# A change to a kernel

A Trainium2 kernel in raw Bass. Each change is traced through the code before it is run; then its result is given, and at the end why.

## The inputs

From the reference program:

~~~python
D_MODEL = 1024
BATCH = 1
SEQ = 256
DEPTH = 1
DEC_BATCH = 8
DEC_SEQ = 8
PAST_LEN = 2048
PAGE_SIZE = 128
S5_WIDTH = D_MODEL // 2
S5_GROUP = 16
S5_NGROUPS = S5_WIDTH // S5_GROUP
S5_STATE = 64
RWKV_WIDTH = D_MODEL - S5_WIDTH
RWKV_HEAD = 64
RWKV_HEADS = RWKV_WIDTH // RWKV_HEAD
RWKV_IN = 4 * RWKV_WIDTH
IN_WIDTH = S5_WIDTH + RWKV_IN
MIX_WIDTH = S5_WIDTH + RWKV_WIDTH
LORA_DECAY = 64
LORA_AAA = 64
LORA_GATE = 128
DECAY_SCALE = 0.6065306597
N_MEM = 256
MEM_HEADS = 4
MEM_HEAD_DIM = D_MODEL // MEM_HEADS
MEM_SCALE = MEM_HEAD_DIM ** -0.5
N_EXPERTS = 32
TOP_K = 4
D_FF = D_MODEL
SWIGLU_LIMIT = 7.0
SWIGLU_ALPHA = 1.702
MOE_BLOCK = 128
RMS_EPS = 1e-5
GN_EPS = 64e-5
kernel_name = "hymba_s5_rwkv7_memxattn_moe_step"
~~~

The reference program's inputs, by name, type and shape:

~~~text
x_prompt: float32 [1, 256, 1024]
x_sample: float32 [8, 8, 1024]
mem_prompt: float32 [1, 256, 1024]
state_s5_re: float32 [1, 8, 32, 64]
state_s5_im: float32 [1, 8, 32, 64]
state_rwkv_shift: float32 [1, 8, 2048]
state_rwkv_wkv: float32 [1, 8, 8, 64, 64]
cache_mem_k: float32 [1, 8, 256, 4, 256]
cache_mem_v: float32 [1, 8, 256, 4, 256]
norm_mix_g: float32 [1, 1024]
w_in: float32 [1, 1024, 2560]
s5_lambda_re: float32 [1, 32, 64]
s5_lambda_im: float32 [1, 32, 64]
s5_log_dt: float32 [1, 32]
s5_b_re: float32 [1, 32, 64, 16]
s5_b_im: float32 [1, 32, 64, 16]
s5_c_re: float32 [1, 32, 16, 64]
s5_c_im: float32 [1, 32, 16, 64]
s5_d: float32 [1, 512]
s5_glu_w: float32 [1, 512, 512]
s5_glu_b: float32 [1, 512]
rwkv_mu: float32 [1, 6, 512]
rwkv_w0: float32 [1, 512]
rwkv_w1: float32 [1, 512, 64]
rwkv_w2: float32 [1, 64, 512]
rwkv_a0: float32 [1, 512]
rwkv_a1: float32 [1, 512, 64]
rwkv_a2: float32 [1, 64, 512]
rwkv_g1: float32 [1, 512, 128]
rwkv_g2: float32 [1, 128, 512]
rwkv_k_k: float32 [1, 512]
rwkv_k_a: float32 [1, 512]
rwkv_r_k: float32 [1, 8, 64]
rwkv_ln_w: float32 [1, 512]
rwkv_ln_b: float32 [1, 512]
w_out: float32 [1, 1024, 1024]
norm_ca_g: float32 [1, 1024]
norm_mem_g: float32 [1, 1024]
w_cq: float32 [1, 1024, 1024]
w_mem_kv: float32 [1, 1024, 2048]
w_co: float32 [1, 1024, 1024]
norm_ffn_g: float32 [1, 1024]
router_w: float32 [1, 1024, 32]
router_b: float32 [1, 32]
ex_w_gu: float32 [1, 32, 1024, 2048]
ex_b_gu: float32 [1, 32, 2048]
ex_w_down: float32 [1, 32, 1024, 1024]
ex_b_down: float32 [1, 32, 1024]
norm_final_g: float32 [1024]
~~~

## The kernel

This version passes the check below. Parts that the changes do not touch are left out, as marked.

~~~python
from contextlib import ExitStack
import numpy as np
import concourse.bass as bass
from concourse import mybir
F32 = mybir.dt.float32
U32 = mybir.dt.uint32
I32 = mybir.dt.int32
ALU = mybir.AluOpType
ACT = mybir.ActivationFunctionType
AX = mybir.AxisListType
P = 128
D = 1024
KT = D // P
TP, NB, TS = 256, 8, 8
T = TP + NB * TS
NM = 256
W5 = 512
CT = W5 // P
GC, NS = 16, 64
BL = 8
NBL = T // BL
PBL = TP // BL
PAIRS = 4
HN = 64
# ... lines 25 to 45 left out
for _name, _n in (("ident", 128), ("ones", 128), ("iota", 128), ("earlier", 128), ("sign", 1), ("ident64", 64), ("onerow", 64),
                  ("headones", 128), ("level", 6 * 64), ("strict", 128), ("incl", 128), ("seqmask", 8), ("carry", T), ("window", T)):
# ... lines 48 to 59 left out
EARLY = 3
PRE = (["in"] * 10 + ["memk"] * 4 + ["glu"] + ["memv"] * 4 + ["out"] * 4 + ["cq"] * 4
# ... lines 62 to 65 left out
def _slots():
    order = [c % EARLY for c in range(MIXER_CHUNKS)]
    free = [s for s in range(EARLY + 1, SLOTS)] + [EARLY] + [order[-EARLY + i] for i in range(EARLY)]
# ... lines 69 to 88 left out
M0 = EARLY * CHUNK
LATE = M0 + CHUNK
ROW = CT * T
RW = [LATE + ROW * i for i in range(12)]
# ... lines 93 to 95 left out
MK, MV, MEMT = (_keep.take(2048) for _ in range(3))
WORK = _keep.at
_w = Regions(WORK)
N1, UWIN, FO, EO, S5O, PWO, UT = (_w.take(n) for n in (KT * T, 8 * T, 1024, 1024, NS5P, 448, CT * (T + 7)))
X0T, YL, KKO, MIX, PEND, SHIFT = (_w.take(n) for n in (T, T, 256, KT * T, 48, 144))
RW += [N1 + ROW * i for i in range(8)]
CAO = RW[10]
# ... lines 103 to 119 left out
YB, HOME_LOAD, GFIN = HOME, 8, HG
assert _w.at <= RX and HTOK >= SMWO + SMW["router_w"][1] and BIAS >= MEMT
LOAD_AT = [EXTRA_AT[EXTRA.index(n)] if c is None else CHUNK * min(EXPERT_SLOT[c:c + 2]) for n, c in enumerate(LOAD_CHUNKS)]
assert all(c is None or abs(EXPERT_SLOT[c] - EXPERT_SLOT[c + 1]) == 1 for c in LOAD_CHUNKS)
assert SCAN + 1024 <= SLOTS * CHUNK and RW[19] + ROW <= X0T and _w.at <= TOTAL
# ... lines 125 to 139 stand in the diff
    yield from [f"t{a}{i}" for i in TILES4 for a in "bvka"]
    yield from [f"g{a}{i}" for i in GRAM_ORDER for a in "bk"]
    yield from [f"y0_{i}" for i in TILES4]
    for lv in range(1, 6):
        for i in TILES4:
# ... lines 145 to 161 left out
def job_names():
    yield from ["pa_x", "u0", "ss_x", "u1", "u2", "u3"]
    for kind, n in MIX_ORDER:
        if kind == "par":
            yield from [f"er{n}", f"ei{n}", f"kk{n}"]
        elif kind == "in":
            yield n
        elif kind == "memsum":
            yield "pa_m"
        elif kind == "memtotal":
            yield "ss_m"
        elif kind == "blk":
# ... lines 174 to 176 left out
        elif kind == "lora_up":
            yield from ["lw", "la", "lg"]
        elif kind == "lora_down":
            yield from [f"{a}{i}" for a in ("dw", "da", "dg") for i in TILES4]
        elif kind == "memk":
            yield f"mk{n}"
        elif kind == "knorm":
            yield from [f"kn{i}" for i in TILES4]
        elif kind == "glu":
# ... lines 186 to 225 left out
        elif name in ROUTER_BANKS:
            bank = ROUTER_BANKS[name]
        elif name in RWKV_JOBS:
# ... lines 229 to 241 left out
def build(nc, a, o):
    with ExitStack() as ctx:
        BIG = ctx.enter_context(nc.sbuf_tensor("big", [P, TOTAL], F32))
        ps = [ctx.enter_context(nc.psum_tensor(f"bank{i}", [P, 512], F32)) for i in range(8)]
        u_dram = nc.dram_tensor("u_windows", [W5 + 1, T], F32)
        sems = {}
        def S(name):
            if name not in sems:
                sems[name] = ctx.enter_context(nc.semaphore(name))
            return sems[name]
# ... lines 252 to 256 left out
        def view(at, *shape, lo=0, hi=P):
            n = int(np.prod(shape))
            v = BIG[lo:hi, at:at + n]
            names = "abcd"[:len(shape)]
            if len(shape) == 1:
                return v
            return v.rearrange(f"p ({' '.join(names)}) -> p {' '.join(names)}", **dict(zip(names, shape)))
        def con(name, lo=0, hi=P):
            at, n = CON[name]
            return BIG[lo:hi, CONO + at:CONO + at + n]
# ... lines 267 to 273 left out
        def over(ap, axis, n):
            v = ap.unsqueeze(axis)
            shape = list(v.shape)
            shape[axis] = n
            return v.to_broadcast(shape)
# ... lines 279 to 299 left out
        memT = view(MEMT, KT, NM)
        m0 = view(M0, CT, NB, HN)
        mkT, mv = view(MK, KT, NM), view(MV, 2, D)
        mix = view(MIX, KT, T)
        uT = view(UT, CT, T + 7)
        uwins = [view(at, 8, T) for at in (UWIN, RW[8])]
        F_r, F_i = (view(FO + 512 * i, PAIRS, P) for i in range(2))
        E_r, E_i = (view(EO + 512 * i, PAIRS, P) for i in range(2))
        ca_r, ca_i = (view(CAO + 1024 * i, PAIRS, BL, 32) for i in range(2))
        pw_r, pw_i = (view(PWO + 144 * i, BL + 1, 16) for i in range(2))
        x0 = view(X0T, 2, PAIRS, NBL)
# ... lines 311 to 317 stand in the diff
        PRJ_ORDER = ("r", "k", "v", "z")
        hidden = {nm: view(RW[8] + i * T, T) for i, nm in enumerate(("dw", "da", "dg"))}
        cbd_r, cbd_i = s5p("cr", 16, 32), s5p("ci", 16, 32)
        xes = [view(SCAN + 320 * i, 2, PAIRS, NBL) for i in range(2)]
        w1, w2 = (view(SCAN + 768 + 64 * i, 2, PAIRS, NB) for i in range(2))
        turn_r, turn_i, rho = view(MV + 1024, PBL, 16), view(MV + 1536, PBL, 16), view(SCAN + 240, 16)
        fade = view(MK + 1536, 16, PBL)
        turned, sums = (view(CAO + 2048 + 256 * i, 2, PAIRS, PBL) for i in range(2))
        cc_r, cc_i = view(RX, 16, GC), view(YL, 16, GC)
        yl = [mix[:, CT + 1 + ct % 3, :] for ct in range(CT)]
# ... lines 328 to 330 left out
        ar = view(RW[10], CT, NC, 2, CH)
# ... lines 332 to 335 left out
        M = view(RW[16], PC, CT, HN)
        um, vm = (view(at, 2, NB // 2 * HN) for at in (RW[0], RW[17]))
        own, seq4 = view(RW[8] + 512, CT, 2, HN), view(RW[8] + 1024, NB // 2)
# ... lines 339 to 365 left out
        prob, sprob = view(PROB, MH, 2, NM), view(SPROB, 2, NM)
# ... lines 367 to 409 left out
        def _(sp):
# ... lines 411 to 413 left out
            sp.dma_start(view(VECO, NVEC), a["vecs"]).then_inc(S("vecs_in"), 16)
            for c in range(NPRE):
                if c == 1:
                    sp.dma_start(view(S5O, NS5P), a["s5p"]).then_inc(S("s5p_in"), 16)
                if c == EARLY:
# ... lines 419 to 425 stand in the diff
                    if SLOT[c] == EARLY:
                        sp.wait_ge(S("wkv_stored"), 16)
                if PREV[c] is not None:
                    computed(sp, LAST_JOB[PREV[c]])
                sp.dma_start(view(SLOT[c] * CHUNK, CHUNK), a["dense"][c]).then_inc(ring_full[SLOT[c]], 16)
# ... lines 431 to 436 left out
            def load(n, e, odd, first=False):
                j, one = n // 2, e * 2 + n % 2
                src = a["w_gu"][one, j * 2 * P:(j + 1) * 2 * P, :].rearrange("(p i) n -> p (i n)", i=2) if j < 4 else \
# ... lines 440 to 445 left out
                sp.dma_start(view(to, 2 * CHUNK), src).then_inc(full, 16)
            def last_loads(it, e, odd, last=False):
                for n in range(8, 12):
# ... lines 449 to 453 left out
                    load(n, e, odd)
            def first_last_loads():
                for n in range(HOME_LOAD + 1, 12):
                    if n % 2:
                        sp.wait_ge(S("load_used"), (n - HOME_LOAD - 1) // 2 + 1)
                    load(n, 0, 0, first=True)
            for n, c in enumerate(LOAD_CHUNKS):
                if n == EXTRA[0]:
# ... lines 462 to 464 left out
                    sp.dma_start(rbias, bass.AP(a["router_b"].tensor, 0, [[0, P], [1, NE]])).then_inc(S("rbias_in"), 16)
# ... lines 466 to 470 left out
                load(n, 0, 0, first=True)
# ... lines 472 to 474 left out
            load(HOME_LOAD, 0, 0, first=True)
# ... lines 476 to 478 left out
            def second_pair():
                for n in range(8):
# ... lines 481 to 488 left out
                    load(n, 1, 1)
                last_loads(1, 1, 1)
            def load_pair(it, e, odd, last=False):
                for n in range(8):
# ... lines 493 to 500 left out
                    load(n, e, odd)
# ... lines 502 to 519 left out
            sp.dma_start(gfin, bass.AP(g, 0, [[0, P], [1, D]])).then_inc(S("gfin_in"), 16)
            for n, h in enumerate((slice(0, CAP), slice(CAP, P))):
                sp.dma_start(gfin2[h, :], bass.AP(g, n * 512, [[0, CAP], [1, 512]])).then_inc(S("gfin_in"), 16)
# ... lines 523 to 534 left out
        def _(pe):
# ... lines 536 to 548 left out
            def partial_sums(job, src, n, ones, ready):
                b = start_job(job)
                for k in range(KT):
                    pe.wait_ge(S(ready), k + 1)
                    last = mm(b[32 * (k % 4):32 * (k % 4) + 32, 0:n], ones[:, 0:32], src[:, k, :], start=(k < 4), stop=(k >= 4))
# ... lines 554 to 558 left out
            def dense(job, w, src, n, kt=KT):
                b = start_job(job)
                for k in range(kt):
                    last = mm(b[:, 0:n], w[:, k, :], src[:, k, :], start=(k == 0), stop=(k == kt - 1))
                end_job(last, job)
            def dense_stream(first, i, job, src, n):
                dense(job, chunk(first + i // 2, 2, KT, P)[:, i % 2], src, n)
            ones, ident, headones = con("ones"), con("ident"), con("headones")
            pe.wait_ge(S("first_ones"), 1)
            partial_sums("pa_x", xsq, T, first_ones, "xsq")
# ... lines 569 to 577 left out
            def s5_params(ct):
                pe.wait_ge(S("s5_f"), ct + 1)
                for nm, src in (("er", F_r), ("ei", F_i)):
                    b = start_job(f"{nm}{ct}")
                    for q in range(PAIRS):
                        last = nc.tensor.transpose(b[:, q * P:(q + 1) * P], src[:, q, :], ident)
                    end_job(last, f"{nm}{ct}")
                b = start_job(f"kk{ct}")
                for q in range(PAIRS):
                    mm(b[:, 32 * q:32 * q + 32], F_r[:, q, :], cbd_r[:, PAIRS * ct + q, :], start=True, stop=False)
# ... lines 588 to 594 stand in the diff
                for q in range(PAIRS):
                    for g in range(2):
                        for ri, e in ((0, E_r), (1, E_i)):
                            at = (ri * PAIRS + q) * NBL
                            last = mm(b[64 * g:64 * g + 64, at:at + NBL], e[:, q, 64 * g:64 * g + 64],
                                      uwin[:, 2 * q + g, BL - 1::BL], start=True, stop=True)
                end_job(last, f"ve{ct}")
                stored(pe, f"kk{ct}")
                b = start_job(f"loc{ct}")
                for g in range(2):
                    for q in range(PAIRS):
                        last = mm(b[32 * q:32 * q + 32, 0:T], kkz[:, 2 * q + g, :], uwin[:, 2 * q + g, :],
                                  start=(g == 0), stop=(g == 1))
                end_job(last, f"loc{ct}")
            def s5_out(ct):
# ... lines 610 to 612 left out
                for j in range(BL):
                    for ri, c in ((0, ca_r), (1, ca_i)):
                        for q in range(PAIRS):
                            last = mm(b[32 * q:32 * q + 32, j * NBL:(j + 1) * NBL], c[:, q, BL - 1 - j, :], x0[:, ri, q, :],
                                      start=(ri == 0), stop=(ri == 1))
                end_job(last, f"st{ct}")
            def mem_k(i):
                pe.wait_ge(S("nmem"), KT)
                dense_stream(FIRST["memk"], i, f"mk{i}", memT, NM)
            def fill(job, k):
                b = start_job(job) if k == 0 else ps[JOB[job][0]]
                if job.startswith("mk"):
                    n = int(job[2])
                    ins = mm(b[:, 0:NM], chunk(FIRST["memk"] + n // 2, 2, KT, P)[:, n % 2, k, :], memT[:, k, :],
# ... lines 627 to 633 left out
            def lora_up():
                pe.wait_ge(S("smw_in"), 16)
                pe.wait_ge(S("z_mixed"), 12)
                for job, w, n, src in (("lw", smw("w1", CT, 64), 64, R[4]), ("la", smw("a1", CT, 64), 64, R[5]),
                                       ("lg", smw("g1", CT, P), P, R[6])):
                    b = start_job(job)
                    for k in range(CT):
                        last = mm(b[0:n, 0:T], w[:, k, :], src[:, k, :], start=(k == 0), stop=(k == CT - 1))
                    end_job(last, job)
            def lora_down():
# ... lines 644 to 648 left out
            def head_sums(nm, src, ready=None, each=0):
                for i in TILES4:
# ... lines 651 to 653 left out
                    end_job(mm(b[:, 0:T], headones, src[:, i, :], start=True, stop=True), f"{nm}{i}")
            for kind, n in MIX_ORDER:
                if kind == "in":
                    dense_stream(FIRST["in"] + 2 + 2 * IN_ORDER.index(n[0]), int(n[1]), n, n1, T)
                elif kind == "memsum":
                    pe.wait_ge(S("consts_in"), 16)
                    partial_sums("pa_m", memsq, NM, ones, "memsq")
                elif kind == "memtotal":
                    total_sums("ss_m", "pa_m", rm, ones)
                elif kind == "par":
                    s5_params(n)
                elif kind == "blk":
# ... lines 666 to 668 left out
                elif kind == "lora_up":
                    lora_up()
                elif kind == "lora_down":
                    lora_down()
                elif kind == "memk":
                    mem_k(n)
                elif kind == "knorm":
                    head_sums("kn", R[6], "kk_squares")
                elif kind == "glu":
                    pe.wait_ge(S("s5_gelu"), CT)
                    w = chunk(FIRST["glu"], CT, CT, P)
                    for i in TILES4:
                        dense(f"gl{i}", w[:, i], mix, T, kt=CT)
# ... lines 682 to 684 left out
            for i in TILES4:
                for nm, src in (("b", Rc[6]), ("v", Rc[2]), ("k", Rc[7]), ("a", ar[:, :, :, 0, :])):
                    b = start_job(f"t{nm}{i}")
                    for c in range(NC):
                        for _, h in halves:
                            last = mm(b[h, c * CH:(c + 1) * CH], src[h, i, c, :], con("ident64")[h, :], start=True, stop=True)
                    end_job(last, f"t{nm}{i}")
            for i in GRAM_ORDER:
                for nm, src in (("b", Rc[6]), ("k", Rc[7])):
                    b = start_job(f"g{nm}{i}")
                    for n in range(4):
                        t, c = (i, n) if i < 4 else (n, PC)
                        for _, h in halves:
                            last = mm(b[h, n * P:(n + 1) * P], src[h, t, c, :],
                                      ar[h, t, c, :, :].rearrange("p a b -> p (a b)"), start=True, stop=True)
                    end_job(last, f"g{nm}{i}")
            for i in TILES4:
                pe.wait_ge(S("a_level"), i + 1)
                b = start_job(f"y0_{i}")
                for c in range(NC):
                    for _, h in halves:
                        last = mm(b[h, c * CH:(c + 1) * CH], al[h, i, c, :], con("ident64")[h, :], start=True, stop=True)
# ... lines 707 to 776 left out
            for i in TILES4:
                pe.wait_ge(S("u_sample"), 1)
                b = start_job(f"ys{i}")
                for _, h in halves:
                    mm(b[h, 0:CH], vT[h, i, PC, :], C2[h, i, PC, :], start=True, stop=False)
                    mm(b[h, 0:CH], U[h, i, PC, :], C1[h, i, PC, :], start=False, stop=False)
                    last = mm(b[h, 0:CH], own[h, i, 1, :], con("ident64")[h, :], start=False, stop=True)
# ... lines 784 to 1061 left out
            def last_pair(it, e, r, odd):
# ... lines 1063 to 1128 left out
                for _, part in sides:
                    last = mm(ps[2][part, 0:1], con("ident64"), row_sq[:, 3:4], start=True, stop=True)
# ... lines 1131 to 1133 left out
        def _(act):
            step = Steps(act, "act_steps")
            af = nc.scalar.activation
            def copy(dst, job, src=None):
                b = computed(act, job)
                step.read_out(af(dst, b[:, 0:T] if src is None else src(b), ACT.Identity), job)
            eps_rms, eps_gn = view(EPS, 1), view(EPS + 1, 1)
            def inverse_root(dst, src, scale, eps, signal, job=None):
                ins = af(dst, src, ACT.Ln, scale=scale, **({} if eps is None else {"bias": eps}))
                step.read_out(ins, job) if job else step(ins)
                step(af(dst, dst, ACT.Exp, scale=-0.5), signal)
# ... lines 1145 to 1151 left out
            for k in range(KT):
                act.wait_ge(S(f"x_in{2 * k // KT}"), 16)
                step(af(xsq[:, k, :], xT[:, k, :], ACT.Square), "xsq")
# ... lines 1155 to 1157 left out
            step(af(rho, view(SCAN, 16), ACT.Exp, scale=float(BL)), "s5_rho")
# ... lines 1159 to 1163 left out
            def store_rows(ct):
                stored(act, f"u{ct}")
                to = bass.AP(u_dram, T + ct * P * T, [[T, 8], [8 * T, GC], [1, T]])
                act.dma_start(to, uT[:, ct, 7:]).then_inc(S(f"u_stored{ct}"), 16)
            def load_windows(ct):
                if ct >= 2:
# ... lines 1170 to 1177 stand in the diff
            store_rows(1)
            act.wait_ge(S("mem_in"), 16)
# ... lines 1180 to 1185 stand in the diff
                copy(E_r, f"er{ct}", lambda b: b[:, :].rearrange("p (q n) -> p q n", q=PAIRS))
                copy(E_i, f"ei{ct}", lambda b: b[:, :].rearrange("p (q n) -> p q n", q=PAIRS))
                if ct == 0:
                    act.wait_ge(S("kk_zero"), 1)
                b = computed(act, f"kk{ct}")[:, 0:128].rearrange("p (q n) -> p q n", q=PAIRS)
                dst = view(KKO, PAIRS, 2, 32)
# ... lines 1192 to 1201 stand in the diff
                    copy(prj[n[0]][:, int(n[1]), :], n)
                elif kind == "par":
# ... lines 1204 to 1214 stand in the diff
                    if n >= 2:
                        act.wait_ge(S("s5_x0"), n - 1)
                    else:
                        act.wait_ge(S("s5_tables"), 1)
                    copy(xes[n % 2], f"ve{n}", lambda b: b[:, 0:2 * PAIRS * NBL].rearrange("p (r q n) -> p r q n", r=2, q=PAIRS))
                elif kind == "gelu":
                    act.wait_ge(S("gelu_arg"), n + 1)
                    step(af(mix[:, n, :], mix[:, n, :], ACT.Tanh, scale=float(np.sqrt(2 / np.pi))), "gelu_tanh")
                elif kind == "lora_up":
                    for job, dst, rows, fn in (("lw", hidden["dw"], 64, ACT.Tanh), ("la", hidden["da"], 64, ACT.Identity),
# ... lines 1225 to 1227 left out
                elif kind == "lora_down":
# ... lines 1229 to 1237 left out
                elif kind == "decay_exp":
                    act.wait_ge(S("decay_sums"), 1)
                    step(af(R[12], R[13], ACT.Exp, scale=-DECAY), "decay_exps")
                    step(af(R[9], R[13], ACT.Exp, scale=DECAY), "decay_exps")
                elif kind == "memk":
                    copy(mkT[:, n, :], f"mk{n}", lambda b: b[:, 0:NM])
                elif kind == "knorm":
                    stored(act, "kn3")
                    inverse_root(R[15], R[15], 1.0, None, "kk_norm")
                elif kind == "glu":
                    for i in TILES4:
                        b = computed(act, f"gl{i}")
                        step.read_out(af(view(UWIN, CT, T)[:, i, :], b[:, 0:T], ACT.Sigmoid, scale=0.5, bias=vec("s5_glu_b", i)), f"gl{i}")
# ... lines 1251 to 1291 left out
            for i in TILES4:
                b = computed(act, f"va{i}")
                step.read_out(af(gn[:, i, :], b[:, 0:T], ACT.Ln, scale=1.0 / HN, bias=eps_gn), f"va{i}")
            for i in TILES4:
                step(af(gn[:, i, :], gn[:, i, :], ACT.Exp, scale=-0.5), "gn")
            for n in range(KT):
                stored(act, f"o{n}")
                step(af(nT[:, n, :], xT[:, n, :], ACT.Identity, scale=vec("norm_ca_g", n)), "x1g")
# ... lines 1300 to 1303 left out
            for h in range(MH):
                act.wait_ge(S("neg_max"), h + 1)
                b = computed(act, f"sp{h}")
                for t in range(2):
                    i = 2 * h + t
                    ins = af(prob[:, h, t, :], b[:, t * NM:(t + 1) * NM], ACT.Exp, bias=mx[:, i:i + 1], scale=SCALE, accum_out=sm[:, i:i + 1])
                    step.read_out(ins, f"sp{h}") if t else step(ins)
            for g in range(2):
                act.wait_ge(S("neg_max"), MH + g + 1)
                b, i = computed(act, f"sb{g}"), 8 + g
                step.read_out(af(sprob[:, g, :], b[:, 0:NM], ACT.Exp, bias=mx[:, i:i + 1], scale=SCALE, accum_out=sm[:, i:i + 1]), f"sb{g}")
# ... lines 1315 to 1322 left out
            for g in range(2):
                for half in range(2):
                    b = computed(act, f"ox{g}{half}")[:, :].rearrange("p (n i r) -> p n i r", n=4, i=4)
                    for n in (0, 2):
                        h = (4 * half + n) // 2
                        dst = oT[:, 4 * half + n:4 * half + n + 2, TP + 32 * g:TP + 32 * g + 32].rearrange("p n (i t) -> p n i t", i=4)
                        ins = af(dst, b[:, n:n + 2, :, h * TS:(h + 1) * TS], ACT.Identity)
# ... lines 1330 to 1339 left out
            for h in range(2):
                for t in range(TT):
                    b, rows = computed(act, f"th{t}{h}"), slice(0, tile_rows[t])
                    step.read_out(af(htok[rows, t, h * 512:h * 512 + 512], b[rows, :], ACT.Identity, scale=rxt[rows, t:t + 1]), f"th{t}{h}")
            act.wait_ge(S("top_shifted"), 1)
            step(af(g4, g4, ACT.Exp), "top_exp")
            def copy_row(h, at):
                act.wait_ge(psum_full[5 + h], at)
                af(hrow[:, h * 512:h * 512 + 512], ps[5 + h][:, :], ACT.Identity).then_inc(psum_free[5 + h], 1)
            def copy_xte(h, at):
                bank = (4, 6)[h]
                act.wait_ge(psum_full[bank], at)
                af(xte[:, 4 * h:4 * h + 4, :], ps[bank][:, :].rearrange("p (k c) -> p k c", k=4), ACT.Identity).then_inc(psum_free[bank], 1)
# ... lines 1353 to 1356 left out
            def expert(it, e, r, odd):
                def sigmoid(h):
                    act.wait_ge(psum_free[h], nth(h, "up", it))
                    af(sig, hg, ACT.Sigmoid, scale=ALPHA).then_inc(S("sigmoid"), 1)
                def copy_act(h, bank):
                    act.wait_ge(psum_full[bank], nth(bank, "act", it))
                    af(actT[:, 4 * h:4 * h + 4, :], ps[bank][:, :].rearrange("p (k c) -> p k c", k=4), ACT.Identity).then_inc(psum_free[bank], 1)
                sigmoid(0)
                act.wait_ge(psum_full[4], nth(4, "gates", it))
                af(gtt, ps[4][:, 0:T], ACT.Identity).then_inc(psum_free[4], 1)
# ... lines 1367 to 1373 left out
                for h, bank in enumerate((7, 4)):
                    act.wait_ge(psum_full[bank], nth(bank, "down", it))
                    af(yb[:, h * 512:h * 512 + 512], ps[bank][:, :], ACT.Identity).then_inc(psum_free[bank], 1)
            def last_pair(it, e, r, odd):
# ... lines 1378 to 1381 left out
                af(gtt, ps[4][:, 0:T], ACT.Identity).then_inc(psum_free[4], 1)
                for h in range(2):
                    act.wait_ge(psum_free[h], nth(h, "up", it))
                    af(sig, hg, ACT.Sigmoid, scale=ALPHA).then_inc(S("sigmoid"), 1)
                for h in range(2):
                    act.wait_ge(S("last_act"), h + 1)
                    af(actT[:, 4 * h:4 * h + 4, :], ps[LAST_ACT[h]][:, :].rearrange("p (k c) -> p k c", k=4), ACT.Identity).then_inc(S("last_act_copied"), 1)
                step(af(view(EPS + 2, 1), view(EPS, 1), ACT.Sqrt))
                for h in range(2):
                    act.wait_ge(S("last_down"), h + 1)
                    af(yb[:, h * 512:h * 512 + 512], ps[LAST_DOWN[h]][:, :], ACT.Identity).then_inc(S("last_rows"), 1)
# ... lines 1393 to 1395 left out
                step(af(rxt[:, 0:1], row_sq[:, 2:3], ACT.Sqrt, scale=1.0 / D, bias=first_half[:, 0:1]), "y_sqrt")
                square(3)
                square(4)
                step(af(rxt[:, 1:2], row_sq[:, 4:5], ACT.Sqrt, scale=1.0 / D, bias=first_half[:, 1:2]), "y_sqrt")
                act.wait_ge(S("y_both"), 1)
                step(af(rxt[:, 2:3], ps[2][:, 0:1], ACT.Sqrt, scale=1.0 / D, bias=eps_rms), "y_sqrt")
            all_passes(act, expert, last_pair)
        @block.gpsimd
        def _(pool):
# ... lines 1405 to 1415 left out
            def power(lo, n, src, by):
                (sr, si), (qr, qi) = src, (over(x, 1, n) for x in by)
# ... lines 1418 to 1436 left out
            step(nc.gpsimd.tensor_copy(fade[:, :, 1:], over(rho, 2, PBL - 1)), "s5_tables")
            def advance(dst, src, lr, li):
                a_r = over(lr, 2, NB)
                a_i = over(li, 2, NB)
                step(tt(w1, src, over(a_r, 1, 2), ALU.mult))
                step(tt(w2[:, 0], src[:, 1], a_i, ALU.mult))
                step(tt(w2[:, 1], src[:, 0], a_i, ALU.mult))
# ... lines 1444 to 1446 left out
            def f_matrices(ct):
                computed(pool, f"kk{ct - 1}")
                qs = slice(PAIRS * ct, PAIRS * ct + PAIRS)
                fr, fi = (x.rearrange("p q (j c) -> p q j c", j=BL) for x in (F_r, F_i))
                tmp = view(MK + 1024, PAIRS, BL, GC)
                pr, pi = (over(p[:, 1:BL + 1, qs].rearrange("p j q -> p q j"), 3, GC) for p in (pw_r, pw_i))
                br, bi = (over(s5p(nm, 16, GC)[:, qs, :], 2, BL) for nm in ("br", "bi"))
# ... lines 1454 to 1459 left out
            def scan(ct):
# ... lines 1461 to 1476 left out
            for ct in range(CT):
                scan(ct)
# ... lines 1479 to 1482 left out
        def _(dve):
# ... lines 1484 to 1516 left out
            one_r, one_i = pw_r[:, BL - 1, :], pw_i[:, BL - 1, :]
            step(tt(one_r, t[0], t[3], mul))
            step(tt(one_i, t[0], t[2], mul))
            step(v.memset(pw_r[:, BL, :], 1.0))
            step(v.memset(pw_i[:, BL, :], 0.0))
# ... lines 1522 to 1536 left out
            br, bi = s5p("br", 16, GC), s5p("bi", 16, GC)
            cr, ci = over(t[8], 2, GC), over(t[9], 2, GC)
            m = [view(SCAN + 256 + 256 * i, 16, GC) for i in range(3)]
# ... lines 1540 to 1547 left out
            def cmul(dst, src, by, n, signal=None):
                (dr, di), (sr, si), (qr, qi) = dst, src, by
                qr, qi = over(qr, 1, n), over(qi, 1, n)
# ... lines 1551 to 1561 left out
            step(tt(cc_r, cbd_r[:, :, 0:GC], cbd_r[:, :, GC:], add))
            step(tt(cc_i, cbd_i[:, :, 0:GC], cbd_i[:, :, GC:], add))
            prev = view(VECO + VEC["prev"][0], 4, CT, NB)
            DELTA = R[7]
            def delta(c):
# ... lines 1567 to 1578 left out
            def mixes(c):
                delta(c)
                share(c, prj[c], "rkv".index(c))
            def f_matrices(ct):
                if ct:
                    computed(dve, f"kk{ct - 1}")
                qs = slice(PAIRS * ct, PAIRS * ct + PAIRS)
                shape = "p q (j c) -> p q j c"
                fr, fi = F_r.rearrange(shape, j=BL), F_i.rearrange(shape, j=BL)
                tmp = view(RW[7], PAIRS, BL, GC)
                pr, pi = (over(p[:, 1:BL + 1, qs].rearrange("p j q -> p q j"), 3, GC) for p in (pw_r, pw_i))
                br, bi = (over(s5p(nm, 16, GC)[:, qs, :], 2, BL) for nm in ("br", "bi"))
# ... lines 1591 to 1596 left out
            def c_matrices(ct):
# ... lines 1598 to 1600 left out
                pr, pi = (over(p[:, 0:BL, qs].rearrange("p j q -> p q j"), 3, GC) for p in (pw_r, pw_i))
                cr, ci = (over(c[:, qs, :], 2, BL) for c in (cc_r, cc_i))
                first, other = (view(MV + 512 * i, PAIRS, BL, GC) for i in range(2))
                if ct == 0:
                    dve.wait_ge(S("ca_zero"), 1)
                for dst, x, y, op in ((ca_r, cr, ci, add), (ca_i, ci, cr, sub)):
                    step(tt(first, pr, x, mul))
                    step(tt(other, pi, y, mul))
                    for g in range(2):
                        h = slice(64 * g, 64 * g + 64)
                        step(tt(dst[h, :, :, GC * g:GC * g + GC], first[h], other[h], op), "s5_ca")
            def scan_blocks(ct):
# ... lines 1613 to 1619 left out
                step(tt(turned, xp, over(c, 1, 2), mul))
# ... lines 1621 to 1623 left out
                step(tt(turned[:, 1], turned[:, 1], sums[:, 1], sub))
                for i in range(2):
                    step(v.tensor_tensor_scan(sums[:, i].rearrange(flat), fade[:, qs].rearrange(flat), turned[:, i].rearrange(flat), 0.0, mul, add))
                step(tt(xp, sums, over(c, 1, 2), mul))
                step(tt(turned[:, 0], sums[:, 1], s, mul))
# ... lines 1629 to 1634 stand in the diff
            def s5_gelu(ct):
                b = computed(dve, f"st{ct}")
                y = yl[ct].rearrange("p (c j) -> p j c", j=BL)
                step.read_out(tt(y, y, b[:, 0:T].rearrange("p (j c) -> p j c", j=BL), add), f"st{ct}")
                z = mix[:, ct, :]
                step(stt(z, yl[ct], 0.044715, yl[ct], mul, mul))
                step(stt(z, z, 1.0, yl[ct], add, mul), "gelu_arg")
            def s5_gated(ct):
                dve.wait_ge(S("gelu_tanh"), ct + 1)
                step(stt(mix[:, ct, :], mix[:, ct, :], 1.0, yl[ct], add, mul), "s5_gelu")
            kk, w, a_, k, r, prod = R[4], R[3], R[7], R[1], R[0], Rc[12]
            def kk_squares():
                computed(dve, "lg")
                for i in TILES4:
                    step(ts(kk[:, i, :], R[1][:, i, :], vec("rwkv_k_k", i), None, mul))
                step(tt(R[6], kk, kk, mul), "kk_squares")
            def decays():
                stored(dve, "dw3")
                for i in TILES4:
                    step(v.tensor_tensor_scan(R[13][:, i, :], con("carry"), R[3][:, i, :], 0.0, mul, add), "decay_sums" if i == 3 else None)
# ... lines 1655 to 1664 left out
                step(tt(kk, kk, R[15], mul))
                step(tt(R[6], kk, a_, mul))
# ... lines 1667 to 1684 left out
            def glu():
                for i in TILES4:
                    stored(dve, f"gl{i}")
                for i in TILES4:
                    step(stt(mix[:, i, :], mix[:, i, :], 0.5, view(UWIN, CT, T)[:, i, :], mul, mul), "s5_gated")
            def mem_norm():
                dve.wait_ge(S("rm"), 1)
                dve.wait_ge(S("mem_in"), 16)
                dve.wait_ge(S("memsq"), KT)
                for k in range(KT):
                    step(stt(memT[:, k, :], memT[:, k, :], vec("norm_mem_g", k), rm, mul, mul), "nmem")
            dve.wait_ge(S("consts_in"), 16)
            for kind, n in MIX_ORDER:
                if kind == "mix":
                    mixes(n)
                elif kind == "delta":
                    delta(n)
                elif kind == "shares":
                    share("z", R[4 + n], 3 + n)
                elif kind == "memnorm":
# ... lines 1705 to 1710 stand in the diff
                    s5_local(n)
                elif kind == "scan":
                    scan_blocks(n)
                elif kind == "gelu":
                    s5_gelu(n)
                elif kind == "gated":
                    s5_gated(n)
                elif kind == "kk":
                    kk_squares()
                elif kind == "decays":
                    decays()
            keys()
            glu()
            strict, incl = (con(nm).rearrange("p (a n) -> p a n", a=2) for nm in ("strict", "incl"))
            level = con("level").rearrange("p (l n) -> p l n", l=6)
            def a_level(lv, i):
                n = NC if lv < 3 else PC
                step(tt(al[:, i, 0:n], AT[:, i, 0:n], over(level[:, lv], 1, n), mul), "a_level")
            for i in GRAM_ORDER:
                kind, blocks = (0, lambda x: x[:, i, 0:PC]) if i < 4 else (1, lambda x: x[:, :, PC])
                for nm, first, second in (("b", AT, C1), ("k", BT, C2)):
# ... lines 1732 to 1736 left out
                    else:
                        step(tt(blocks(first), b[:, :, 0, :], over(strict[:, kind], 1, 4), mul))
                    step.read_out(tt(blocks(second), b[:, :, 1, :], over(incl[:, kind], 1, 4), mul), f"g{nm}{i}")
            for i in TILES4:
                b = computed(dve, f"y0_{i}")[:, 0:T].rearrange("p (c n) -> p c n", c=NC)
                step.read_out(tt(X[:, i], b, over(con("ident64"), 1, NC), add), f"y0_{i}")
                step(tt(XI[:, i], al[:, i], over(con("ident64"), 1, NC), add))
# ... lines 1744 to 1754 left out
            seq = con("seqmask")
            step(tt(seq4, seq[:, 0:4], seq[:, 4:8], add))
            for i in TILES4:
                tmp = view(RW[8], 2, NB // 2, HN)
                b = computed(dve, f"us{i}")[:, :].rearrange("p (a s n) -> p a s n", a=2, s=NB // 2)
                step.read_out(tt(tmp, b, over(over(seq4, 2, HN), 1, 2), mul), f"us{i}")
# ... lines 1761 to 1765 left out
            for c in range(PC):
# ... lines 1767 to 1770 left out
                scale = over(pend[:, :, c], 2, HN)
                if c:
                    step.read_out(tt(M[:, c], b, M[:, c - 1], add), f"m_{c}")
                    step(tt(M[:, c], M[:, c], scale, mul), "m_ready")
                else:
                    step.read_out(tt(M[:, 0], b, scale, mul), "m_0")
            step(tt(U[:, :, PC], own[:, :, 0], H[:, :, PC], add), "u_sample")
            for i in TILES4:
                if i >= 2:
                    computed(dve, f"sf{i - 2}1")
                for src, dst, signal in ((U, um, None), (vT, vm, "uv_masked")):
                    step(tt(dst[:, i % 2].rearrange("p (s n) -> p s n", s=NB // 2), over(src[:, i, PC], 1, NB // 2), over(seq4, 2, HN), mul), signal)
            for i in TILES4:
# ... lines 1784 to 1786 left out
                step(tt(m0[:, i], m0[:, i], over(pend[:, i, PC:], 2, HN), mul), "m0_done")
# ... lines 1788 to 1791 left out
            for i in TILES4:
# ... lines 1793 to 1796 left out
                step(tt(mix[:, CT + i, :], y, R[5][:, i, :], mul), "mix_ready")
# ... lines 1798 to 1815 left out
            for g in range(2):
                b = computed(dve, f"sb{g}")
                step(v.reduce_max(mx[:, 8 + g:9 + g], b[:, 0:NM], AX.X))
                step(ts(mx[:, 8 + g:9 + g], mx[:, 8 + g:9 + g], -SCALE, None, mul), "neg_max")
            for h in range(MH):
                stored(dve, f"sp{h}")
                step(v.reciprocal(sm[:, 2 * h:2 * h + 2], sm[:, 2 * h:2 * h + 2]))
                step(tt(prob[:, h], prob[:, h], over(sm[:, 2 * h:2 * h + 2], 2, NM), mul), "prob")
# ... lines 1824 to 1827 left out
            ident4 = con("ident").rearrange("p (r e) -> p e r", r=4)
            for n in range(KT):
# ... lines 1830 to 1832 left out
                if n == 2:
# ... lines 1834 to 1838 left out
                    step(cp(biasrow.rearrange("p (s c) -> p s c", s=2), over(pick[:, 0:2], 2, CAP)), "bias_picked")
# ... lines 1840 to 1863 left out
            step(tt(eq4, over(over(con("iota")[:, 0:NE], 1, TOPK), 1, TT), over(idxf[:, :, 0:TOPK], 3, NE), ALU.is_equal))
# ... lines 1865 to 1867 left out
            step(tt(g4, top[:, :, 0:TOPK], over(top[:, :, 0], 2, TOPK), sub), "top_shifted")
            tabt = tab4.rearrange("p n a t s -> p a t n s")
            iota = over(con("iota")[:, 0:CAP], 1, 2 * TT)
# ... lines 1871 to 1873 left out
            step(stt(sel6, iota, 1.0, over(ranks, 2, CAP), add, ALU.is_equal), "selected")
# ... lines 1875 to 1880 left out
            step(tt(g4, g4, over(gsum, 2, TOPK), mul))
            step(tt(eqg, eq4, over(g4, 3, NE), mul))
# ... lines 1883 to 1886 left out
            step(cp(gate4.rearrange("p t (r e) -> p t r e", r=4), over(gate, 2, 4)), "gates")
# ... lines 1888 to 1901 left out
            def expert(it, e, r, odd, last=False):
# ... lines 1903 to 1908 left out
                tt(selg6, sel6, over(weights, 2, CAP), mul).then_inc(S("weighted"), 1)
                dve.wait_ge(S("weighted"), it + 1)
                if last:
                    step(v.memset(wide[:, P:], 0.0))
                    step(cp(wide[:, 0:P], con("ident")), "wide")
                else:
                    chain(cp(cur[:, 0:12], tab.rearrange("p e s -> p (e s)")[:, bass.ds(e * 12 + 12, 12)]))
                    dve.wait_ge(psum_full[6], nth(6, "sum5", it, 1))
                    tt(sel6, iota, over(ranks, 2, CAP), ALU.is_equal).then_inc(S("selected"), 1)
# ... lines 1918 to 1931 left out
                cp(biasrow.rearrange("p (s c) -> p s c", s=2), over(pick[:, bass.ds(e * 2 + 2, 2)], 2, CAP)).then_inc(S("bias_picked"), 1)
# ... lines 1933 to 1990 left out
def _layout(x, np_):
# ... lines 1992 to 1996 left out
    glu = x["s5_glu_w"][0].reshape(4, P, 4, P).transpose(1, 2, 0, 3).reshape(1, P, -1)
# ... lines 1998 to 2055 left out
~~~

## The check

Each version is built for the chip and then run in the instruction-level simulator with its race detector on. The run must end, and the outputs must be finite and agree with the reference within bounds. A version can fail by a data race, a semaphore race, a deadlock, NaN or inf, wrong values, a read of memory that it has not written, or a refusal by the build. The simulator fills memory that was never written with NaN and refuses most reads of bytes that still belong to an earlier tile. The race detector takes semaphore waits and drains, with what follows from them, as order. Queue order serves between TensorE's matmuls and transposes, except in the row-tile case below; on another engine it does not order a compute instruction's write after an earlier compute instruction's read, whatever the distance. It also counts as data races, when nothing orders them, two engines on one PSUM bank and 32-partition quadrant, reads included; two matmuls from different row tiles of one tiling mode into one bank and quadrant; and two Pool instructions in which different Q7 cores both read or both write the same 16 partitions, the cores being counted from each operand's start partition. A wait on an engine's compute instruction covers its earlier compute instructions. Most reads of SBUF or PSUM bytes last written under another tensor's name are refused, padding included.

## Change 1, to the kernel above

~~~diff
--- before.py
+++ after.py
@@ -125,15 +125,15 @@
 def _tiles(kind, name, lo, hi):
     return [(kind, f"{name}{i}" if name else i) for i in range(lo, hi)]
 IN_ORDER = "kzrv"
-MIX_ORDER = [("in", "k0"), ("memsum", 0), ("win", 0), ("in", "k1"), ("f", 0), ("in", "k2"), ("win", 1), ("c", 0), ("in", "k3"),
-             ("par", 0), ("memtotal", 0), ("in", "z0"), ("f", 1), ("blk", 0), ("load", 2), ("memroot", 0), ("par", 1), ("scan", 0), ("y", 0),
-             ("in", "z1"), ("mix", "k"), ("blk", 1), ("load", 3), ("out", 0), ("scan", 1), ("y", 1), ("win", 2), ("in", "z2"), ("c", 1),
-             ("win", 3), ("in", "z3"), ("out", 1), ("par", 2), ("gelu", 0), ("gated", 0), ("c", 2), ("in", "r0"), ("delta", "z"),
-             ("blk", 2), ("scan", 2), ("y", 2), ("gelu", 1), ("in", "r1"), ("shares", 0), ("gated", 1), ("out", 2), ("par", 3), ("in", "r2"),
-             ("shares", 1), ("shares", 2), ("gelu", 2), ("c", 3), ("gated", 2), ("blk", 3), ("scan", 3), ("y", 3), ("in", "r3"), ("in", "v0"),
-             ("out", 3), ("mix", "r"), ("lora_up", 0), ("in", "v1"), ("memnorm", 0), ("in", "v2"), ("in", "v3"), ("kk", 0), ("gelu", 3),
-             ("mix", "v"), ("gated", 3), ("lora_down", 0), ("knorm", 0), ("decays", 0), ("memk", 0), ("decay_exp", 0), ("memk", 1),
-             ("memk", 2), ("memk", 3), ("memk", 4), ("memk", 5), ("glu", 0)]
+MIX_ORDER = [("in", "k0"), ("memsum", 0), ("f", 0), ("in", "k1"), ("in", "k2"), ("in", "k3"), ("memtotal", 0), ("par", 0), ("c", 0),
+             ("memroot", 0), ("in", "z0"), ("win", 0), ("blk", 0), ("load", 2), ("f", 1), ("y", 0), ("win", 1), ("scan", 0), ("in", "z1"),
+             ("mix", "k"), ("par", 1), ("in", "z2"), ("out", 0), ("blk", 1), ("gelu", 0), ("in", "z3"), ("scan", 1), ("par", 2), ("win", 2),
+             ("in", "r0"), ("c", 1), ("load", 3), ("in", "r1"), ("out", 1), ("blk", 2), ("y", 1), ("delta", "z"), ("par", 3), ("in", "r2"),
+             ("in", "r3"), ("shares", 0), ("c", 2), ("gelu", 1), ("win", 3), ("in", "v0"), ("scan", 2), ("out", 2), ("shares", 1), ("in", "v1"),
+             ("y", 2), ("memnorm", 0), ("in", "v2"), ("blk", 3), ("shares", 2), ("gelu", 2), ("lora_up", 0), ("gated", 0), ("c", 3),
+             ("gated", 1), ("in", "v3"), ("scan", 3), ("kk", 0), ("out", 3), ("y", 3), ("mix", "r"), ("memk", 0), ("gelu", 3), ("mix", "v"),
+             ("memk", 1), ("gated", 2), ("memk", 2), ("lora_down", 0), ("knorm", 0), ("gated", 3), ("decays", 0), ("memk", 3), ("decay_exp", 0),
+             ("memk", 4), ("memk", 5), ("glu", 0)]
 TILES4 = range(4)
 GRAM_ORDER = (4, 0, 1, 2, 3)
 def rwkv_names():
@@ -311,7 +311,7 @@
         kkz = view(KKO, 8, 32)
         R = [view(at, CT, T) for at in RW]
         Rc = [view(at, CT, NC, CH) for at in RW]
-        xsq, memsq, rm = view(UWIN, KT, T), view(RW[8], KT, NM), view(MK, NM)
+        xsq, memsq, rm = view(UWIN, KT, T), view(RW[2], KT, NM), view(MK, NM)
         xg, first_ones = view(RW[4], KT, T), view(MIX, P)
         prj = {"r": R[0], "k": R[1], "v": R[2], "z": R[3]}
         dlt = {"r": R[4], "k": R[5], "v": R[6], "z": R[7]}
@@ -419,7 +419,7 @@
                     sp.dma_start(view(CONO, NCON), a["consts"]).then_inc(S("consts_in"), 16)
                     sp.dma_start(memT, a["memT"]).then_inc(S("mem_in"), 16)
                     sp.dma_start(view(SMWO, NSMW), a["smw"]).then_inc(S("smw_in"), 16)
-                if c == 2 * EARLY:
+                if c == 4 * EARLY:
                     sp.dma_start(m0, a["m0"]).then_inc(S("m0_in"), 16)
                 if SLOT[c] >= EARLY and PREV[c] is None:
                     sp.wait_ge(S("mix_ready"), CT)
@@ -588,7 +588,10 @@
                     last = mm(b[:, 32 * q:32 * q + 32], F_i[:, q, :], cbd_i[:, PAIRS * ct + q, :], start=False, stop=True)
                 end_job(last, f"kk{ct}")
             def s5_block(ct):
-                pe.wait_ge(S("uwin"), (BL - 1) * (ct + 1))
+                if ct < 1:
+                    pe.wait_ge(S("uwin"), ct + 1)
+                else:
+                    pe.wait_ge(S("uwin_places"), (BL - 1) * (ct - 0))
                 uwin = uwins[ct % 2]
                 stored(pe, f"ei{ct}")
                 b = start_job(f"ve{ct}")
@@ -1170,8 +1173,9 @@
                     computed(act, f"loc{ct - 2}")
                 act.wait_ge(S(f"u_stored{ct}"), 16)
                 act.wait_ge(S(f"u_stored{ct - 1}" if ct else "front_stored"), 16)
-                src = bass.AP(u_dram, T + ct * P * T - 7, [[1, BL], [8 * T, GC], [1, 8 * T]])
-                act.dma_start(uwins[ct % 2].rearrange("p g t -> p (g t)"), src).then_inc(S(f"uwin_in{ct % 2}"), 16)
+                for tap in range(BL):
+                    src = bass.AP(u_dram, T + ct * P * T + tap - 7, [[8 * T, GC], [1, 8 * T]])
+                    act.dma_start(uwins[ct % 2][tap * GC:(tap + 1) * GC].rearrange("p g t -> p (g t)"), src).then_inc(S(f"uwin_in{ct % 2}"), 16)
             act.wait_ge(S("u_pad"), 1)
             act.dma_start(bass.AP(u_dram, T - 7, [[7, 1], [1, 7]]), uT[0:1, 0, 0:7]).then_inc(S("front_stored"), 16)
             store_rows(0)
@@ -1180,6 +1184,7 @@
             for k in range(KT):
                 step(af(memsq[:, k, :], memT[:, k, :], ACT.Square), "memsq")
             load_windows(0)
+            load_windows(1)
             store_rows(2)
             store_rows(3)
             def s5_params(ct):
@@ -1192,10 +1197,10 @@
                 step(af(dst[:, :, 0, 0:16], b[:, :, 0:16], ACT.Identity))
                 step.read_out(af(dst[:, :, 1, 16:32], b[:, :, 16:32], ACT.Identity), f"kk{ct}")
             def mask_windows(ct):
-                act.wait_ge(S(f"uwin_in{ct % 2}"), 16 * (ct // 2 + 1))
+                act.wait_ge(S(f"uwin_in{ct % 2}"), 16 * BL * (ct // 2 + 1))
                 w = uwins[ct % 2].rearrange("p g t -> p (g t)")
                 for j in range(BL - 1):
-                    step(af(w[:, j::BL], w[:, j::BL], ACT.Identity, scale=con("window")[:, j:j + 1]), "uwin")
+                    step(af(w[:, j::BL], w[:, j::BL], ACT.Identity, scale=con("window")[:, j:j + 1]), "uwin_places")
             act.wait_ge(S("consts_in"), 16)
             for kind, n in MIX_ORDER:
                 if kind == "in":
@@ -1204,11 +1209,10 @@
                     s5_params(n)
                 elif kind == "load":
                     load_windows(n)
-                elif kind == "win":
+                elif kind == "win" and n >= 1:
                     mask_windows(n)
                 elif kind == "memsum":
                     norm_parts(rm, "m")
-                    load_windows(1)
                 elif kind == "memroot":
                     norm_roots(rm, "m", "rm")
                 elif kind == "blk":
@@ -1629,6 +1633,9 @@
                 step(tt(turned[:, 1], sums[:, 0], s, mul))
                 step(tt(xp[:, 0], xp[:, 0], turned[:, 0], sub))
                 step(tt(xp[:, 1], xp[:, 1], turned[:, 1], add), "s5_scanned")
+            def mask_windows(ct):
+                dve.wait_ge(S(f"uwin_in{ct % 2}"), 16 * BL * (ct // 2 + 1))
+                step(tt(uwins[ct % 2], uwins[ct % 2], over(con("window"), 1, 8), mul), "uwin")
             def s5_local(ct):
                 b = computed(dve, f"loc{ct}")
                 step.read_out(stt(yl[ct], uT[:, ct, 7:], vec("s5_d", ct), b[:, 0:T], mul, add), f"loc{ct}")
@@ -1705,6 +1712,8 @@
                     mem_norm()
                 elif kind == "f":
                     f_matrices(n)
+                elif kind == "win" and n < 1:
+                    mask_windows(n)
                 elif kind == "c":
                     c_matrices(n)
                 elif kind == "y":
~~~

### Trace

1. The hunks, in order.
 - `MIX_ORDER`: the PE, ACT and DVE items are permuted, and with them the PSUM bank sequence from `job_names`.
 - `memsq`: moves from `RW[8]` to `RW[2]`, 8*256 = 2048 columns.
 - SP: the `m0` load moves from c == 6 to c == 12.
 - PE `s5_block`: ct 0 waits `uwin` >= 1, the others wait `uwin_places` >= 7*ct.
 - `load_windows`: one DMA becomes eight of 16 partitions, on `uwin_in{ct % 2}`.
 - ACT: `load_windows(1)` is issued right after load 0.
 - ACT `mask_windows`: new count, new signal name, only n >= 1.
 - DVE: new `mask_windows` for window 0.

2. Do the eight DMAs fill the same bytes? The old source was `[[1, BL], [8*T, GC], [1, 8*T]]` from T + ct*P*T - 7, so partition tap*16+g held address base + tap + g*2560. The new one adds `tap` to the offset and writes `[tap * GC:(tap + 1) * GC]`. For tap 0, partitions 0..15 start at base; for tap 3, 48..63 at base+3; for tap 7, 112..127 at base+7. The last address is T + ct*P*T + 15*2560 + 2559 = T + (ct+1)*128*T - 1, which is inside the row block. The lowest for ct 0 is T - 7, the front written under `front_stored`. The bytes are identical.

3. Do the counts meet? Each load adds 8*16 = 128. The waits are 16*8*(ct//2+1): 128 for ct 0 and 1, 256 for ct 2 and 3. The Trainium skill on DMA warns that DMAs sharing a semaphore mix their increments. Here every wait asks for the full sum of all issued. Load 2 shares `uwin_in0` with load 0, but ACT issues it after `computed(act, "loc0")`. PE made loc0 after `uwin` >= 1, and DVE raised that after seeing 128. Load 3 waits loc1, which follows ACT's own `win 1`. No increment of a later load can meet an earlier wait.

4. PE waits. `uwin` has one incrementer, the DVE step for window 0, and blk 0 asks for 1. `uwin_places` gains 7 per ACT mask: 7, 14, 21. blk 1 asks 7*1, blk 2 asks 14, blk 3 asks 21. The order has win 1 before blk 1, win 2 before blk 2 and win 3 before blk 3. The counts agree.

5. Is the DVE mask the same arithmetic? ACT multiplies columns j, j+8, ... by `con("window")[:, j:j+1]` for j = 0..6 and leaves j = 7. DVE multiplies [128, 8, 320] by `window` [128, 320] repeated over axis 1. Since 320 = 40*8, the phase agrees for each g if the constant has period 8. `window` is T wide in the constant table, which suits that reading; its filling lines are left out. Both operands are SBUF fp32 starting at partition 0, and DVE has waited `consts_in`. The write is exactly in place. `uwins[0]` was filled by DMA before it.

6. Window 1 is now loaded at once. `uwins[1]` covers `RW[8]` and `RW[9]`, 2560 columns. Is `memsq` still there? No, it moved. Load 1 needs `u_stored1` and `u_stored0`; both stores precede it on ACT. The `load_windows(1)` line removed from `memsum` carried an order after pa_m, needed only while `memsq` shared the place. Earlier readers of the last 512 columns would be in left-out lines; none printed uses them before.

7. `memsq` at `RW[2]` spans `RW[2]` and 768 columns of `RW[3]`. Who writes there next? ACT copies z0 to `R[3][:, 0]`. The order has memsum, k1, k2, k3, par 0, memroot, then z0. PE finishes pa_m before the z0 job, so `computed` for z0 covers those reads; v0 to `R[2]` comes later. `xg` is at `RW[4]`, `DELTA` and the f temporary at `RW[7]`. The k projection is in `R[1]`. No printed overlap.

8. `hidden` lies in `RW[8]`, under window 1. lora_up on ACT writes it after `lw`. blk 3 precedes lora_up on PE, and a wait on PE's instruction covers earlier ones. Closed.

9. Does delaying `m0` stall the SP? Chunks 0 to 14 (in 10, memk 4, glu 1) use slots 0..2, so c = 12 comes before the `mix_ready` wait. Chunk 11 waits on chunk 8's v1, so the DMA is issued before anything that depends on m0. Its region is M0, outside `RW`. Chunk use stays k, z, r, v, memk, glu, so `PREV` chains remain forward.

10. Producer before consumer in the new order: f 0, par 0, blk 0, scan 0, out 0; f 1 after par 0, as `computed(dve, "kk0")` needs. c 1 follows out 0, c 2 follows out 1, c 3 follows out 2. par 1, 2, 3 follow blk 0, 1, 2, so E and `kkz` are free when ACT copies. scan n follows blk n, and out n follows scan n. ve3 waits `s5_x0` >= 2, given on Pool after scan 1, whose DVE part is earlier. No inversion.

11. Could a late bank reader deadlock? loc1 is read at y 1, after blk 2. The jobs after it are z3, er2, ei2, kk2, r0, r1, st1, ve2. With eight banks in rotation ve2 waits for y 1. DVE before y 1 needs st0, ve1 and loc1, none behind ve2. For loc2, v1 waits on y 2, and DVE before that needs st1 and ve2. Both run through. The bank rule itself is left out.

12. Shared rows. `yl` repeats after three: y 3 must follow gated 0, and it does. All gelu, gated indices stay ascending, so their counts hold. delta z is followed by shares 0, 1, 2 with no other delta between; mix r comes after shares 2. lora_up's `z_mixed` 12 has all three shares ahead. mix r now follows kk: kk uses `R[4]`, `R[6]`, `R[1]`, while the delta uses `R[7]` and the result `R[0]`. No clash on the printed definitions. lora_down still follows mix v; its lines are left out.

13. `rm` is `MK` columns 0..255, also `mkT[:, 0]`. memk 0 on PE waits `nmem` = 8, reached after every read of `rm`. `fade` at MK+1536 is untouched by memk 0..5, which end at 1535. Pool's temporary at MK+1024 is done before par 3, ahead of memk 4.

14. Weighing. No fault appears in counts, places or order. The riskiest new access is the early window 1 DMA into `RW[8]`, closed by `memsq` moving to `RW[2]` and by z0 coming after pa_m. What remains is unseen early scratch in `RW[2]`, `RW[3]` or late `RW[9]`, and the left-out waits. The forecast is a pass.

Verdict before the run: it passes the check (chance of passing: 78 in 100).

### Result

The version passed the check. It also gave the right result on a Trainium2 chip.

## Why change 1 passed

A near version failed with a data race:

~~~text
RaceCondition: Single-core race (core 0)
WRITE(big) without proper synchronization with prior op READ(big) which is PE instruction #50, but this WRITE is only synchronized with PE instructions through #25. The current op is SDMA packets on HWDGE queue of Activation (qActDynamicHW) engines 0,1,2,3,4,5,6,7,8,9,10,11,12,13,14,15 (#11 on engine 0).
Prior Instruction I-851 :  PE Matmult wait:S[memsq]>=1 out=[dt.float32@bank7_set:[[512, 32], [1, 256]]] in=[dt.float32@big_set+18432:[[53200, 128], [1, 256]], dt.float32@big_set+27484:[[53200, 128], [1, 32]]] start_tensor_calc=True stop_tensor_calc=False tile_size=(128, 32) tile_position=(0, 0) 
[cut]
~~~

From that version to this one (the hunks that bear on the fault; 6 others are left out):

~~~diff
--- before.py
+++ after.py
@@ -312,5 +312,5 @@
         R = [view(at, CT, T) for at in RW]
         Rc = [view(at, CT, NC, CH) for at in RW]
-        xsq, memsq, rm = view(UWIN, KT, T), view(RW[8], KT, NM), view(MK, NM)
+        xsq, memsq, rm = view(UWIN, KT, T), view(RW[2], KT, NM), view(MK, NM)
         xg, first_ones = view(RW[4], KT, T), view(MIX, P)
         prj = {"r": R[0], "k": R[1], "v": R[2], "z": R[3]}
~~~

The place most likely to break is the early `load_windows(1)`. Its eight DMAs fill `uwins[1]`, which is `view(at, 8, T)` at `RW[8]`, 2560 columns. The old call stood after `norm_parts(rm, "m")`. Now ACT issues it right behind `load_windows(0)`, with waits only on `u_stored1` and `u_stored0`, and neither says anything about PE's `pa_m`.

The near version already had that early call but kept `memsq` at `view(RW[8], KT, NM)`. The message names PE `Matmult wait:S[memsq]>=1` with a [1, 256] moving operand, so it is the first `pa_m` matmul reading `memsq`. The write comes from `qActDynamicHW` and is ordered with PE only through #25, against read #50. It is likely the first DMA of window 1, since the message gives no destination.

`view(RW[2], KT, NM)` takes the read off those bytes: 2048 columns, all of `RW[2]` and 768 of `RW[3]`. The next printed writer there is ACT's copy of `z0`. It waits on a PE job issued after `pa_m`, and a wait on an engine's compute instruction covers its earlier compute instructions. The deciding rule, that a DMA's write must be ordered after another engine's read of the same bytes, comes from the message and the check. The six other hunks between the two versions are not shown; they are listed only as not bearing on the fault.

The trace in hindsight. The forecast was right. Steps 6 and 7 decided it: step 6 put window 1 over `RW[8]` and `RW[9]` and saw that the removed call had carried the order after `pa_m`. Step 7 placed `memsq` in `RW[2]` and part of `RW[3]`, with `z0` behind it. 

Step 5 guessed the contents of `window`, step 9 the slots of chunks 0 to 14, and step 11 the bank rotation. Steps 6, 7 and 12 left unseen scratch and lines open. The simulator pass settles these for the checker, the chip's right result for the values there. How the detector would judge window 1's load with `memsq` at `RW[2]` but without the other hunks is not run.

To carry over. When a DMA into reused SBUF is issued earlier, list what still reads those bytes and check that the DMA's remaining waits cover each reader. If a buffer is moved to make room, find the next writer at its new place and what orders it after the last read.
